# A change to a kernel

A Trainium2 kernel in Tile. Each change is traced through the code before it is run; then its result is given, and at the end why.

## The inputs

From the reference program:

~~~python
D_MODEL = 1024
BATCH = 1
SEQ = 2048
DEPTH = 1
DEC_BATCH = 8
DEC_SEQ = 8
PAST_LEN = 4096
PAGE_SIZE = 128
ATT_GROUPS = ((128, 1), (512, 4), (2048, 16))
N_GROUPS = 3
ATT_HEADS = 8
ATT_HEAD_DIM = 64
ATT_WIDTH = ATT_HEADS * ATT_HEAD_DIM
WIN_STEPS = 128
ATT_SCALE = ATT_HEAD_DIM ** -0.5
N_BUCKETS = 32
MAX_DISTANCE = 2048
N_BIAS_HEADS = N_GROUPS * ATT_HEADS
M_HEADS = 4
M_WIDTH = D_MODEL
M_V_DIM = M_WIDTH // M_HEADS
M_QK_DIM = M_V_DIM // 2
CONV_WIDTH = 4
M_CHUNK = 64
EPS = 1e-6
PROJ_SIZES = (N_GROUPS * ATT_WIDTH, N_GROUPS * ATT_WIDTH, N_GROUPS * ATT_WIDTH, ATT_WIDTH,
              M_WIDTH, M_WIDTH, M_WIDTH, M_HEADS, M_HEADS, D_MODEL, D_MODEL)
PROJ_WIDTH = sum(PROJ_SIZES)
kernel_name = "dilated_attn_mlstm_gated_hybrid_step"
~~~

The reference program's inputs, by name, type and shape:

~~~text
x_prompt: float32 [1, 2048, 1024]
x_sample: float32 [8, 8, 1024]
cache_kv_w128: float32 [1, 8, 128, 2, 8, 64]
cache_kv_w512: float32 [1, 8, 512, 2, 8, 64]
cache_kv_w2048: float32 [1, 8, 2048, 2, 8, 64]
state_conv: float32 [1, 8, 3, 1024]
state_C: float32 [1, 8, 4, 256, 128]
state_n: float32 [1, 8, 4, 128]
state_m: float32 [1, 8, 4]
c_prompt: float32 [1, 1024]
c_sample: float32 [8, 1024]
rel_table: float32 [32, 24]
norm_gain: float32 [1, 1024]
w_ada: float32 [1, 1024, 3072]
b_ada: float32 [1, 3072]
w_in: float32 [1, 1024, 10248]
b_if: float32 [1, 8]
conv_w: float32 [1, 4, 1024]
conv_b: float32 [1, 1024]
w_mq: float32 [1, 4, 256, 128]
w_mk: float32 [1, 4, 256, 128]
m_norm: float32 [1, 1024]
m_skip: float32 [1, 1024]
w_pa: float32 [1, 512, 1024]
w_pm: float32 [1, 1024, 1024]
w_out: float32 [1, 1024, 1024]
final_gain: float32 [1024]
~~~

## The kernel

This version passes the check below. Parts that the changes do not touch are left out, as marked.

~~~python
from itertools import chain, islice
from contextlib import ExitStack, contextmanager
import numpy as np
import concourse.bass as bass
import concourse.tile as tile
from concourse import mybir
from concourse._compat import with_exitstack
F32 = mybir.dt.float32
F16 = mybir.dt.float16
I32 = mybir.dt.int32
AF = mybir.ActivationFunctionType
OP = mybir.AluOpType
AX = mybir.AxisListType
PSUM = bass.MemoryType.PSUM
DRAM = bass.MemoryType.DRAM
P = 128
D = 1024
NKB = 8
# ... lines 19 to 38 left out
GN = 15
GS = (2, 5, 8)
# ... lines 41 to 94 left out
def trunk(ctx: ExitStack, tc: tile.TileContext, I, C, O, dbg=None, stop=None):
    nc = tc.nc
    dbg = dbg or {}
    const = ctx.enter_context(tc.tile_pool(name="const", bufs=1))
    small = ctx.enter_context(tc.tile_pool(name="small", bufs=4))
    dr = ctx.enter_context(tc.tile_pool(name="dr", bufs=1, space=DRAM))
    cur = {}
    def sbuf(name, bufs=1, side=None):
        return tc.tile_pool(name=name, bufs=bufs, side=side, reuse_waits="tile")
# ... lines 104 to 110 left out
    def pss():
        return bank("s")
    def pst():
        return bank("t")
    def pso():
        return bank("o")
    ident = const.tile([P, P], F32, name="ident")
    nc.sync.dma_start(ident, C["ident"])
    mhalf = const.tile([P, 32], F32, name="mhalf")
    nc.gpsimd.memset(mhalf, -0.5)
    def dview(t, off, ap):
        return bass.AP(tensor=t.tensor, offset=t.offset + off, ap=ap)
    eng = [0]
    def evac(out, in_, scale=None, which=None):
        eng[0] ^= 1
        w = eng[0] if which is None else which
        if w == 0:
            if scale is None:
# ... lines 129 to 131 left out
        else:
            if scale is None:
                nc.vector.tensor_copy(out, in_)
            else:
# ... lines 136 to 145 stand in the diff
        zpad[-1][1] = True
        return zpad[-1][0]
    def pow2_begin(mx, n):
        pt = pst()
        nc.tensor.transpose(pt[:, :P], mx, ident)
        for z in zpad:
            if z[0] is mx:
                z[1] = False
        zrow.append(zrow.pop(0))
        assert not zrow[-1][1]
        zrow[-1][1] = True
# ... lines 157 to 164 stand in the diff
        nc.tensor.matmul(pb[:, :n], lhsT=m1.to_broadcast([P, P]), rhs=ident[:, :n], start=True, stop=True)
        p2 = small.tile([P, n], F32, tag="p2", name="p2")
        nc.vector.tensor_scalar(p2.bitcast(I32), pb[:, :n].bitcast(I32), 0x7F800000, None, op0=OP.bitwise_and)
        nc.vector.tensor_scalar(p2, p2, floor, None, op0=OP.max)
        return p2
    def up_scale(p2, n, tag):
        s = small.tile([P, n], F32, tag=tag, name=tag)
# ... lines 172 to 177 stand in the diff
        with ExitStack() as es:
            for e in (nc.vector.engine, nc.scalar.engine):
                ins = next((i for i in reversed(traced) if i.engine == e), None)
                if ins is not None:
                    es.enter_context(tc.issue_after(ins))
            yield
    class Blocks:
        def __init__(self, blocks, xscale, floor=2.0 ** -100, tiles=None):
            self.n, self.xscale, self.floor = len(blocks), xscale, floor
            self.raws = []
            self.hl = None
            for ap in blocks:
                nk, nw = ap.shape[0] // P, ap.shape[1]
                if tiles:
                    r, self.hl = tiles
                else:
# ... lines 194 to 206 stand in the diff
            u = small.tile([P, self.n], F32, tag="wun", name="wun")
            nc.vector.tensor_scalar(u, p2, self.xscale, 2.0 ** -13, op0=OP.mult, op1=OP.mult)
# ... lines 209 to 217 stand in the diff
            for i, (r, nk, nw) in enumerate(self.raws):
                hl = self.hl or cur["w"].tile([P, 2, NKB, P], F16, tag="w", name="whl", bufs=8)
                hi, lo = hl[:, 0], hl[:, 1]
                rv, hv, lv = (x[:, :nk, :nw] for x in (r, hi, lo))
                nc.scalar.activation(hv, rv, AF.Copy, scale=s[:, i:i + 1])
                nc.vector.scalar_tensor_tensor(lv, rv, s[:, i:i + 1], hv, op0=OP.mult, op1=OP.subtract)
                out.append((hi, lo))
                if i + 1 < n:
                    yield
            self.raws = None
# ... lines 228 to 235 stand in the diff
                pass
        def get(self):
            return self.out
    def load_blocks(blocks, xscale, floor=2.0 ** -100):
        w = Blocks(blocks, xscale, floor)
        w.measure()
        w.split()
        return w.get()
    NA = 9
    ada = const.tile([P, 24, NA], F32, name="ada")
    gsc = const.tile([P, NKB, NA], F32, name="gsc")
    ssc = const.tile([P, NKB, NA], F32, name="ssc")
    inv_sh = const.tile([P, 1], F32, name="inv_sh")
    qk_e = const.tile([P, 3], F32, name="qk_e")
    id16 = const.tile([P, P], F16, name="id16")
    nc.vector.tensor_copy(id16, ident)
    cT = const.tile([P, NKB * NA + 32 - NA], F32, name="cT")
    nc.gpsimd.memset(cT[:, NKB * NA:], 0.0)
    sel = const.tile([P, NA], F32, name="sel")
# ... lines 255 to 257 left out
    bgT = const.tile([P, 32], F32, name="bgT")
# ... lines 259 to 267 left out
    def ada_pieces(wa, j0, nj, row):
        pr = pss()
        for k in range(2):
            for q in range(4):
                nc.tensor.matmul(pr[32 * q:32 * q + 32, :nj * P], lhsT=cT[:, (2 * q + k) * NA:(2 * q + k) * NA + 32], rhs=wa[:, 2 * q + k, :nj * P],
# ... lines 273 to 275 left out
        evac(row[:, :nj * P], pr[:, :nj * P], which=1 if nj > 1 else 0)
        yield 0
        pa = pst()
# ... lines 279 to 282 left out
    band_d = dr.tile([24, P, BANDL], F32, name="band_d")
# ... lines 284 to 290 left out
    with sbuf("setup", side="right") as su:
# ... lines 292 to 409 left out
        for g in range(3):
            pb = pst()
# ... lines 412 to 417 left out
        first.split(later=True)
# ... lines 419 to 431 left out
        mx = max_cols()
# ... lines 433 to 438 left out
        p2 = pn2[:, 0:1]
# ... lines 440 to 443 left out
        pn = pn2[:, 1:2]
# ... lines 445 to 449 left out
        gate_w = Blocks([w_in[:, IFO:IFO + 8]], inv_sh, tiles=(const.tile([P, NKB, 8], F32, name="wifr"),
                                                               const.tile([P, 2, NKB, 8], F16, name="wifh")))
# ... lines 452 to 470 left out
    if "h" in dbg:
        with tc.tile_pool(name="dbgp", bufs=2) as dp:
# ... lines 473 to 504 left out
        for _ in pieces:
            pass
    def weave(*streams):
        live = [[s[2] if len(s) > 2 else 0.0, k, s[0], s[1]] for k, s in enumerate(streams)]
# ... lines 509 to 537 left out
    def gates(arena):
        room = [[t, 0] for t in arena]
# ... lines 540 to 561 left out
        (wif,), _ = gate_w.get()
# ... lines 563 to 707 left out
    def gate_half(b, i, h, tg_tile, between=lambda ci: None, queue=nc.sync):
        k, j = h
        ws, u = b.get()
        u2 = small.tile([P, 1], F32, tag="u2g", name="u2g")
        nc.vector.tensor_scalar(u2, u[:, i:i + 1], 0.5, None, op0=OP.mult)
        for ci, (o, n) in enumerate(CH):
            pg = yield from proj_g(ws[i], ci)
# ... lines 715 to 721 left out
    early = {}
    a_d = dr.tile([4, P, NT], F32, name="a_d")
    zs_t = const.tile([P, 4, NS], F32, name="zs_t")
    qs_d = dr.tile([3, 4, P, NS], F32, name="qs_d")
    ks_d = dr.tile([3, 4, P, NS], F32, name="ks_d")
    vs_d = dr.tile([NS, 3, 512], F32, name="vs_d")
    amax = const.tile([P, 8], F32, name="amax")
# ... lines 729 to 738 left out
    def paced(after):
        pace = small.tile([P, 1], F32, tag="pace", name="pace")
        return nc.gpsimd.tensor_tensor(pace, after, after, op=OP.add).ins
    def shift_some(n, after):
        with tc.issue_after(paced(after)):
            for _ in range(min(n, len(shifts))):
                nc.gpsimd.dma_start(*shifts.pop())
    with sbuf("att") as at:
        def attn_load(hp, g):
            c0 = g * 512 + hp * P
            z = [w_in[:, ZAO + hp * P:ZAO + (hp + 1) * P]] if g == 2 else []
            return Blocks([w_in[:, QO + c0:QO + c0 + P], w_in[:, KO + c0:KO + c0 + P],
                           w_in[:, VO + c0:VO + c0 + P]] + z, inv_sh, WFLOOR)
# ... lines 752 to 758 stand in the diff
        H0, H1 = slice(0, 64), slice(64, P)
        units = [(hp, g) for hp in range(4) for g in range(3)]
        weights, U = {}, {}
        def begin(i):
            hp, g = units[i]
# ... lines 764 to 768 left out
            x["KS"] = at.tile([P, 2, SEQ], F16, tag="ks", bufs=2, name="KS")
            x["bias"] = bias = at.tile([P, 2, nblk * P], F32, tag=f"bias{nblk}", bufs=2, name="bias")
            for h in range(2):
                row = (g * 8 + hp * 2 + h) * P * BANDL
                nc.sync.dma_start(bias[:, h, :], dview(band_d, row + 383 - nblk * P, [[BANDL - 1, P], [1, nblk * P]]))
            x["iqk"] = iqk = small.tile([P, 4], F32, tag="iqk", name="iqk")
# ... lines 775 to 779 left out
            x["qks"] = at.tile([P, 2, NS], F32, tag="qks", bufs=2, name="qks")
            x["uq"] = uq = small.tile([P, 1], F32, tag="uq", name="uq")
            nc.vector.tensor_scalar(uq, u[:, 0:1], 0.125, None, op0=OP.mult)
        def src_of(i, pp):
            g = units[i][1]
# ... lines 785 to 789 left out
        def dst_of(i, t, ci):
            g = units[i][1]
            return t[:, CH[ci][0]:CH[ci][0] + 512] if g == 0 else by_group(t, g, ci)
        def q_proj(i, ci):
            x = U[i]
            if "QS" not in x:
                x["QS"] = at.tile([P, 2, SEQ], F16, tag="qs", bufs=2, name="QS")
            pp = yield from proj_g(x["w"][0], ci)
# ... lines 798 to 801 left out
        def k_proj(i, ci):
            x = U[i]
            pp = yield from proj_g(x["w"][1], ci)
# ... lines 805 to 808 left out
        def v_proj(i, ci):
            x = U[i]
            if units[i][1]:
                if "vT" not in x:
                    x["vT"] = at.tile([P, SEQ], F32, tag="og", bufs=3, name="vT")
                pp = yield from proj_g(x["w"][2], ci)
                evac(dst_of(i, x["vT"], ci), src_of(i, pp), x["u"][:, 2:3])
                x["ready"] = 4 * (ci == 3)
            else:
                pp = yield from proj_g(x["w"][2], ci)
                x["vc"][ci] = vc = at.tile([P, 512], F32, tag="th", bufs=1, name="vc")
                evac(vc, pp, x["u"][:, 2:3])
                x["ready"] = ci + 1
        def turns(i, most):
            hp, g = units[i]
            x = U[i]
            for _ in range(most):
# ... lines 826 to 828 left out
                if i:
                    need = 4 * t4 + 3 + (units[i - 1][1] == 0)
# ... lines 831 to 834 left out
                pv = pst()
                for j in range(4):
                    nc.tensor.transpose(pv[:, j * P:(j + 1) * P], tl(src, j), ident)
                x["v"][t4] = v = at.tile([P, 4, P], F32, tag="v", bufs=4, name="v")
# ... lines 839 to 847 left out
        def k_out(i):
            hp, g = units[i]
# ... lines 850 to 852 left out
            for qd in quads:
                pk = pst()
                for j, ti in enumerate(qd):
                    c0 = j * P
# ... lines 857 to 863 stand in the diff
                elif g == 1:
                    nc.sync.dma_start(kvo.rearrange("(i r) c -> i r c", r=4), kt)
                else:
                    nc.sync.dma_start(kvo.rearrange("(u s) c -> u s c", s=16)[:, qd[0]:qd[0] + 4, :], kt)
                yield 256 * len(qd)
        def new_kv(i):
            hp, g = units[i]
# ... lines 871 to 877 left out
            kvn = at.tile([NS, 2, P], F32, tag="kvn", bufs=1, name="kvn")
            evac(kvn[:, 1], pv[:NS, :P], x["u"][:NS, 2:3])
            nc.sync.dma_start(vs_d[:, g, hp * P:(hp + 1) * P], kvn[:, 1])
            pk = pst()
# ... lines 882 to 886 left out
        def prepare(i, step):
            def queued(pieces):
                while True:
                    with behind():
                        if next(pieces, 0) == 0:
                            return
                    yield
            if i + 1 == len(units):
                if not step:
                    yield from queued(early["g"].measure_pieces())
                    yield
                    yield from queued(early["x"].measure_pieces())
                else:
                    with behind():
                        early["g"].turn()
                    yield
                    with behind():
                        early["x"].turn()
                return
            ahead = weights[i + 1]
            if step:
                with behind():
                    ahead.turn()
                yield
                yield from queued(ahead.split_pieces())
# ... lines 912 to 914 left out
        def attn(i):
# ... lines 916 to 918 left out
            W = nblk * P
            x["nm"] = nm = at.tile([P, 2, 16], F32, tag="nm", bufs=2, name="nm")
            x["sm"] = sm = at.tile([P, 2, 16], F32, tag="sm", bufs=2, name="sm")
            pr, pTs = {}, {}
            def keys(ti):
                prev = nblk == 2 and (ti > 0 if g == 0 else ti % 4 > 0)
                return ti - 1 if prev else ti
            def scores(t2):
# ... lines 927 to 937 left out
                for ti, k0, a, b in tiles:
                    nk = b - a
                    pr[ti] = at.tile([P, 2, W], F32, tag="pr", bufs=2, name="pr")
# ... lines 941 to 946 left out
            def turn(ti):
                nb = ti + 1 - keys(ti)
                pT = pst()
                for h in range(2):
                    for b2 in range(nb):
                        nc.tensor.transpose(pT[:, (h * nb + b2) * P:(h * nb + b2 + 1) * P], pr[ti][:, h, b2 * P:(b2 + 1) * P], ident)
                del pr[ti]
                pTs[ti] = at.tile([P, 4, P], F32, tag="pTs", bufs=2, name="pTs")
                evac(pTs[ti][:, :2 * nb, :].rearrange("p a b -> p (a b)"), pT[:, :2 * nb * P])
# ... lines 956 to 1028 left out
                st = at.tile([P, 768], F32, tag="wb", bufs=4, name="st")[:32].rearrange("p (g k u) -> p g k u", g=3, k=2)
                wd = at.tile([P, 768], F32, tag="wb", bufs=4, name="wd")[:32].rearrange("p (k g u) -> p k g u", k=2, g=3)
# ... lines 1031 to 1053 left out
                    th = at.tile([P, 512], F32, tag="th", bufs=1, name="th")
# ... lines 1055 to 1063 left out
                    wb = at.tile([P, 768], F32, tag="wb", bufs=4, name="wb")
# ... lines 1065 to 1098 left out
        def sample_bias():
            row = P * BANDL
            for g in range(3):
                for t0, n in ([(0, 4), (4, 4)] if g == 1 else [(0, 8)]):
                    def part(col, w, first, step):
                        nc.gpsimd.dma_start(dview(sb_d, t0 * SBL + col, [[8 * SBL, 8], [SBL, n], [1, w]]),
                                            dview(band_d, 8 * g * row + first, [[row, 8], [step, n], [1, w]]))
# ... lines 1106 to 1110 left out
        def fill(i):
            hp, g = units[i]
            if i + 1 < len(units):
                weights[i + 1] = attn_load(*units[i + 1])
            else:
                early["g"], early["x"] = gate_load(halves[0:1]), x_load_m(0)
            begin(i)
            after = i > 1 and g == 1
            if after:
                yield 1
                yield from tail[0]()
            order = AORD[2 if after else 0 if g else 1]
            out = weighed = iter(())
            for step, f in enumerate(order):
                if f == "q" and after:
                    tail[1]()
                    tail[2]()
                for ci in range(5):
                    if f == "v" and ci == (4 if g else 3):
                        break
                    for k, cost in enumerate(dict(q=q_proj, k=k_proj, v=v_proj)[f](i, ci)):
                        yield cost
                        if k == 3 and f == "v" and not g:
                            yield from turns(i, 1)
                        if k == 5:
                            yield from islice(out, 1)
                        if k == PK and ci:
                            next(weighed, 0)
# ... lines 1139 to 1141 left out
                if step < 2:
                    weighed = prepare(i, step)
                    next(weighed, 0)
            yield from out
            yield from new_kv(i)
        tail = []
        def begin_combine(i):
# ... lines 1149 to 1167 stand in the diff
        def last_mix():
            for k, cost in enumerate(chain(tail[3](), tail[4]())):
                yield cost
# ... lines 1171 to 1176 stand in the diff
            k = len(tgs)
            if k == 0:
                tgs.append(at.tile([P, SEQ], F32, tag="qs", bufs=2, name="tg"))
                return tgs[0][:, 0:512]
            tgs.append(0)
            return tgs[0][:, k * 512:(k + 1) * 512] if k < 4 else at.tile([P, 512], F32, tag="th", bufs=1, name="th")
        def z_last():
            early["z"] = zo_load(0, "z")
            with behind():
                early["g"].split()
            for k, cost in enumerate(tail[0]()):
                yield cost
                if k == ZM:
                    with behind():
                        early["z"].measure()
                if k == ZM + 14:
                    with behind():
                        early["z"].turn()
        weights[0] = first
        weights[1] = attn_load(*units[1])
        begin(0)
        for ci in range(5):
# ... lines 1199 to 1208 left out
        for i, (hp, g) in enumerate(units):
            if g == 0:
                st_d = dr.tile([3, 2, 2, SEQ], F32, tag="st_d", bufs=2, name="st_d")
# ... lines 1212 to 1215 left out
            if i + 1 < len(units):
                streams.append((fill(i + 1), 24 * (3 * 2048 + 2 * NS) + 3072 + 1024 + (24 * NT if after else 0), 0))
            else:
                begin_combine(i)
                streams.append((z_last(), 24 * NT, ZLAG))
            if 1:
                if i == 0:
                    streams.append((gates([at.tile([P, SEQ], F32, tag="og", bufs=3, name="gat0"),
                                           at.tile([P, 768], F32, tag="wb", bufs=4, name="gat1"),
                                           at.tile([P, 768], F32, tag="wb", bufs=4, name="gat2"),
                                           at.tile([P, 512], F32, tag="th", bufs=1, name="gat3")]), GN, 0))
# ... lines 1227 to 1259 left out
    for tag, shape, bufs in (("hr", [P, 4, 257], 2), ("c0", [P, 4, 2, P], 2), ("c0T", [P, 4, 257], 1), ("zo", [P, 2, 512], 2),
                             ("qt", [P, 512], 2), ("wqk", [P, 2, 2, P], 2), ("xq", [P, 2, 515], 3), ("c2", [P, 2, 512], 3),
                             ("tmp", [P, 512], 4), ("mq", [P, 512], 2), ("mk", [P, 512], 2), ("ab", [P, 4, P], 2)):
# ... lines 1263 to 1271 left out
    heads = {}
# ... lines 1273 to 1276 left out
        heads[h] = dict(x=x_load_m(h) if h else early["x"], wqk=wqk)
    def begin_zo(h, k):
        heads[h][k] = zo_load(h, k) if h else early[k]
# ... lines 1280 to 1303 left out
        th = tmp()[:, :n]
        nc.scalar.activation(th, cv, AF.Tanh, scale=0.5)
        nc.vector.scalar_tensor_tensor(out, th, 1.0, cv, op0=OP.add, op1=OP.mult)
# ... lines 1307 to 1350 left out
        S["wb"] = wb = mw.tile([P, 512], F32, tag="wib", bufs=1, name="wib")
# ... lines 1352 to 1444 left out
    def cell(h, ci):
# ... lines 1446 to 1472 left out
        def output(j):
            first = ci == 0 and j == 0
            pn = pso()
# ... lines 1476 to 1503 left out
    def cell_s(h):
# ... lines 1505 to 1538 left out
        pn = bank("q")
        nc.tensor.matmul(pn[:NS, :257], lhsT=w, rhs=vs, start=True, stop=False)
        for b4 in range(2):
# ... lines 1542 to 1545 left out
            for b2 in range(2):
                pt = pst()
                for b in range(2):
                    for e in range(2):
                        nc.tensor.transpose(pt[:, (2 * b + e) * P:(2 * b + e + 1) * P], c0[:, 2 * b2 + b, e], ident)
                evac(c0T[:, 2 * b2:2 * b2 + 2, 0:256], pt.rearrange("p (b v) -> p b v", b=2))
# ... lines 1552 to 1555 left out
            for b in range(4):
                nc.tensor.matmul(pn[:NS, :257], lhsT=qm[:, 4 * b4 + b], rhs=c0T[:, b], start=False,
                                 stop=b4 == 1 and b == 3)
            for _ in range(4):
# ... lines 1560 to 1570 left out
        nc.scalar.activation(hr[:, 0], pn[:NS, :257], AF.Copy)
# ... lines 1572 to 1581 left out
        pT = pst()
# ... lines 1583 to 1590 left out
        return r
    st = {}
    cur["tags"] = list(PRE)
    begin_x(0)
    for k in "zo":
# ... lines 1596 to 1603 stand in the diff
    end_o(0)
    run(stage_x(0, 1))
    vas = [mc.tile([P, 257], F32, name=f"va{k}") for k in range(2)]
    for t in vas:
        nc.gpsimd.memset(t[:, 256:257], 1.0)
# ... lines 1609 to 1618 left out
    more, pend = dict(turned=iter(())), {}
    was = {}
    def ada_g(k):
# ... lines 1622 to 1624 left out
        yield from ada_pieces(was.pop(k), k, 1,
                              lambda: mw.tile([P, 2, 8, 11], F32, tag="xs", bufs=1, name="row").rearrange("p a b c -> p (a b c)"))
    def fill(c):
        h, ci = cells[c]
        nh = h + 1
# ... lines 1630 to 1632 left out
            shift_some(3, st[h, ci]["qt"][:, 0:1])
        if ci == 0 and nh < 4:
            begin_x(nh)
        if c == 12:
            for j in range(16, 16 + ADAA):
# ... lines 1638 to 1660 stand in the diff
            end_z(nh)
# ... lines 1662 to 1674 stand in the diff
            yield from stage_zo(*cells[c + 1])
        if ci == 0:
            yield from stage_zo(h, 4)
        if ci == 2 and nh < 4:
# ... lines 1679 to 1685 stand in the diff
            run(more["turned"])
            next(ahead)
# ... lines 1688 to 1694 stand in the diff
            pend[1] = gate_load(halves[2:4])
            def between(ci):
                if ci == 0:
# ... lines 1698 to 1711 stand in the diff
        for _ in range(after):
            yield 1
        for blk in range(2):
            turn_out(h, ci, blk)
            for _ in range(1 if blk else TG):
# ... lines 1717 to 1720 left out
    FX, FQ_, FZ = 2 * 8 * 3 * 512, 2 * 2 * 4 * 512, 4 * 8 * 3 * 512
    sample = None
    for c, (h, ci) in enumerate(cells):
        start = len(nc.cur_bb.bb.instructions)
        cost = (FX if c < 14 else 0) + (FQ_ + FZ if c < 15 else 0) + ((FX + FQ_ + FZ) // 8 if ci == 0 else 0)
        cost += 1024 * len(ADAC.get(c, ())) + (24 * NT if c == 15 else 0)
        if c < 15:
            streams = [(cell(h, ci), len(CELL)), (fill(c), cost)]
        else:
            streams = [(chain(cell(h, ci), side(c, END)), len(CELL) + END + 2), (fill(c), cost)]
# ... lines 1731 to 1734 left out
        if ci in (1, 2):
# ... lines 1736 to 1742 left out
        if stop == f"m{h}" and ci == 3:
            phm.close()
            return
    phm.close()
    if "mout" in dbg:
# ... lines 1748 to 1753 stand in the diff
    phs = ExitStack()
    sa = phs.enter_context(sbuf("sa"))
    caches = [I[f"cache_kv_w{w}"][0] for w in WIN]
    NR = (1, 4, 8)
    sbias = sa.tile([P, 432], F32, name="sbias")
    snew = sa.tile([P, 5, 16], F32, name="snew")
    nc.sync.dma_start(snew, C["snew"])
    sbl = sa.tile([P, SBL - 384], F32, name="sbl")
    for hp in range(4):
        for t, c0, c1 in ((sbias, 0, 384), (sbl, 384, SBL)):
            nc.sync.dma_start(t[32 * hp:32 * hp + 32, 0:c1 - c0], dview(sb_d, 16 * hp * SBL + c0, [[0, 2], [SBL, 16], [1, c1 - c0]]))
# ... lines 1765 to 1772 left out
    qs = sa.tile([P, 3, 4, NS], F32, name="qs")
    ks = sa.tile([P, 3, 4, NS], F32, name="ks")
    nc.sync.dma_start(qs, qs_d.rearrange("g h p t -> p g h t"))
    nc.sync.dma_start(ks, ks_d.rearrange("g h p t -> p g h t"))
    qn = sa.tile([P, 3, 4, 32], F32, name="qn")
    nc.gpsimd.memset(qn, 0.0)
    qm, pm = [], []
    for g in range(3):
        q_ = sa.tile([P, 2, 4, NR[g], 32], F32, name=f"qm{g}")
        nc.gpsimd.memset(q_, 0.0)
        qm.append(q_)
        p_ = sa.tile([P, 2, NR[g], 4, 32], F32, name=f"pm{g}")
        nc.gpsimd.memset(p_, 0.0)
        pm.append(p_)
    as_t = sa.tile([P, 4, NS], F32, name="as_t")
# ... lines 1788 to 1792 left out
    AHEAD = dict(kt=6, vt=9)
    ahead = {}
    for k, tag in enumerate(("kt", "vt")):
        ahead[tag] = ([(k, bp_, g, b2, r) for bp_ in range(4) for g in range(3) for b2 in range(2) for r in range(NR[g])], [])
    def cache_load(tag):
        todo, there = ahead[tag]
        if todo:
            k, bp_, g, b2, r = todo.pop(0)
            cv = caches[g][2 * bp_ + b2].rearrange("(i r) two h e -> two r i (h e)", r=DIL[g])
# ... lines 1802 to 1808 stand in the diff
                t0 = (2 * bp_ + b2) * 8
                c0 = b2 * 16 + h2 * 8
                nc.vector.tensor_copy(qn[p0:p0 + 64, :, :, c0:c0 + 8], qs[p0:p0 + 64, :, :, t0:t0 + 8])
                nc.vector.tensor_copy(qm[0][p0:p0 + 64, b2, :, 0, c0:c0 + 8], qs[p0:p0 + 64, 0, :, t0:t0 + 8])
                nc.vector.tensor_copy(sub(qm[1], p0, 64, b2 * 512 + c0, [[128, 4], [33, 4], [4, 2]]),
# ... lines 1814 to 1825 stand in the diff
                nc.tensor.matmul(pL[32 * hp:32 * hp + 32, g * P:(g + 1) * P], lhsT=qm[g][:, b2, hp, r, :],
                                 rhs=kT[:, hp * P:(hp + 1) * P], start=b2 == 0 and r == 0,
                                 stop=b2 == 1 and r == NR[g] - 1, skip_group_check=True)
        turned = []
        for g, b2, r in blocks:
            kt = ahead["kt"][1].pop(0)
            pk = pst()
            for hp in range(4):
                nc.tensor.transpose(pk[:, hp * P:(hp + 1) * P], kt[:, hp * P:(hp + 1) * P], ident)
            kT = sa.tile([P, 512], F32, tag="kT", bufs=4, name="kTs")
            evac(kT, pk)
            cache_load("kt")
            if bp_ == 0 and g == 2 and (b2 == 1 or r == 7):
                cache_load("vt")
            turned.append((kT, g, b2, r))
            if len(turned) > NL:
                for _ in range(NL):
                    logits(*turned.pop(0))
            yield KC
        yield 1
        for x in turned:
            logits(*x)
        for g in range(3):
# ... lines 1849 to 1854 stand in the diff
        nc.vector.tensor_tensor_reduce(pr, pL[:, :432], sbias, scale=-1.0, scalar=3.0e38, op0=OP.add, op1=OP.min, accum_out=ngm)
        nc.scalar.activation(pr, pr, AF.Exp, scale=-1.0, bias=ngm, accum_out=rsm)
        nc.vector.reciprocal(rsm, rsm)
        for _ in range(SW[0]):
            yield 1
        pT, pN = pss(), pss()
        for g in range(3):
            nc.tensor.transpose(pT[:, g * P:(g + 1) * P], pr[:, g * P:(g + 1) * P], ident)
            nc.tensor.transpose(pN[:16, g * P:(g + 1) * P], pr[:, 384 + 16 * g:400 + 16 * g], ident)
        pn = sa.tile([16, 3, P], F32, tag="pn", name="pn")
        nc.vector.tensor_copy(pn.rearrange("p a b -> p (a b)"), pN[:16, :384])
        for b2 in range(2):
            nc.vector.tensor_copy(sub(pm[0], 0, P, b2 * 128 + b2 * 16, [[32, 4], [1, 16]]),
                                  sub(pT, 0, P, b2 * 16, [[32, 4], [1, 16]]))
            for k in range(2):
                nc.vector.tensor_copy(sub(pm[1], 0, P, b2 * 512 + b2 * 16 + 4 * k, [[129, 4], [32, 4], [8, 2]]),
                                      sub(pT, 0, P, 128 + b2 * 16 + 4 * k, [[1, 4], [32, 4], [8, 2]]))
            nc.vector.tensor_copy(sub(pm[2], 0, P, b2 * 1024 + b2 * 16, [[129, 8], [32, 4], [8, 2]]),
# ... lines 1873 to 1878 stand in the diff
            for hp in range(4):
                nc.tensor.matmul(pO[32 * hp:32 * hp + 32, 0:P], lhsT=pm[g][:, b2, r, hp, :], rhs=vt[:, hp * P:(hp + 1) * P],
                                 start=i == 0, stop=False, skip_group_check=True)
            cache_load("vt")
            if i % NV == NV - 1:
                yield NV * VC
        yield len(blocks) % NV * VC
        for g in range(3):
            for hp in range(4):
                nc.tensor.matmul(pO[32 * hp:32 * hp + 32, 0:P], lhsT=pn[:, g, 32 * hp:32 * hp + 32],
                                 rhs=vn[:, g, hp * P:(hp + 1) * P], start=False, stop=g == 2, skip_group_check=True)
        ot = sa.tile([P, P], F32, tag="ot", name="ot")
        nc.vector.tensor_scalar(ot, pO[:, :P], rsm, None, op0=OP.mult)
        yield 1
        yield 1
        pX = pss()
        nc.tensor.transpose(pX[:, :P], ot, ident)
        for h2 in range(2):
            nc.vector.tensor_copy(as_t[64 * h2:64 * h2 + 64, :, 16 * bp_:16 * bp_ + 16].rearrange("p h (b t) -> p h b t", b=2),
                                  sub(pX, 64 * h2, 64, h2 * 8, [[32, 4], [16, 2], [1, 8]]))
    a3 = sa.tile([P, SEQ], F32, name="a3")
    def tg_tile():
        return gw.tile([P, 512], F32, tag="tg", bufs=4, name="tg")
    shift_some(len(shifts), pend[1].get()[1][:, 0:1])
    pend[3] = gate_load(halves[6:8])
    phf = ExitStack()
    F = {}
    def sample_end():
# ... lines 1907 to 1909 left out
        nc.vector.tensor_reduce(amax[:, 4:5], as_t, axis=AX.XY, op=OP.max, apply_absolute_value=True)
# ... lines 1911 to 1913 left out
        mx = max_cols()
        nc.vector.tensor_reduce(mx[:, 0:1], amax[:, 0:5], axis=AX.X, op=OP.max)
        nc.vector.tensor_reduce(mx[:, 1:2], mmax[:, 0:40], axis=AX.X, op=OP.max)
        m1 = pow2_begin(mx, 2)
        for _ in range(SW[2]):
            yield 1
        pam = pow2_end(m1, 2)
# ... lines 1921 to 1937 left out
    def f_measure(i):
        mx = max_cols()
        nc.vector.tensor_reduce(mx[:, 0:1], raws[i][0], axis=AX.XY, op=OP.max, apply_absolute_value=True)
        raws[i].append(mx)
    def f_turn(i):
        raws[i].append(pow2_begin(raws[i].pop(), 1))
# ... lines 1944 to 1950 stand in the diff
        nc.vector.tensor_scalar(u, p2.to_broadcast([P, n]), x, None, op0=OP.mult)
        hi, lo = (t[:, :, c * P:(c + n) * P] for t in F[nm_])
        nc.scalar.activation(hi, r, AF.Copy, scale=s)
        nc.vector.scalar_tensor_tensor(lo, r, s, hi, op0=OP.mult, op1=OP.subtract)
    def f_step(t):
        n = len(fblocks)
        with behind():
# ... lines 1958 to 1977 left out
    def f_steps():
        if t[0] < len(fblocks) + 4:
            f_step(t[0])
            t[0] += 1
            if t[0] == len(fblocks) + 4:
                with behind():
                    f_sample()
    def all_gates():
        for j in range(1, 8):
            for k in range(2):
                def between(ci):
# ... lines 1989 to 2000 stand in the diff
                        nc.sync.dma_start(a3, a_d[3, :, 0:SEQ])
# ... lines 2002 to 2019 stand in the diff
            yield whole * (FE - SF - SL) / (len(fblocks) + 4)
    whole = (4 * ((KC + VC) * 26 + 3 + SW[0] + SW[1]) + SW[2]) / SF
    start = len(nc.cur_bb.bb.instructions)
    weave((all_gates(), 14 * 24 * NT, 0), (all_samples(), whole, SL))
# ... lines 2024 to 2039 left out
    def gate_rows():
        nc.vector.tensor_copy(gsr.rearrange("p k (b t) -> p k b t", t=8), ada[:, 16:24, 1:NA, None].to_broadcast([P, NKB, 8, 8]))
        for k in range(2):
            pg, pg2 = pss(), pss()
# ... lines 2044 to 2069 left out
    def out_rows(ci, o, m, th, tlo, um, last=False):
# ... lines 2071 to 2077 left out
        for nh, cs in enumerate(cols):
# ... lines 2079 to 2093 left out
    for ci in (4, 0, 1, 2, 3):
# ... lines 2095 to 2101 left out
        for j in range(NKB):
            js = slice(j * P, (j + 1) * P)
            x = []
            for k, (hi, lo, nk, w) in enumerate(((ah, al, 4, F["wpa"]), (mh, ml, 8, F["wpm"]))):
# ... lines 2106 to 2110 left out
                pb = pmm()
# ... lines 2112 to 2123 left out
        mx = max_cols()
        nc.vector.tensor_reduce(mx[:, 0:1], gmx, axis=AX.X, op=OP.max)
        p2 = pow2_of(mx, 1)
# ... lines 2127 to 2166 left out
~~~

## The check

Each version is built for the chip and then run in the instruction-level simulator with its race detector on. The run must end, and the outputs must be finite and agree with the reference within bounds. A version can fail by a data race, a semaphore race, a deadlock, NaN or inf, wrong values, a read of memory that it has not written, or a refusal by the build. The simulator fills memory that was never written with NaN and refuses most reads of bytes that still belong to an earlier tile. Tile gives a tile its slot at its first write; tiles of one tag take their slots in the order in which the code first writes them, while other ready work may be reordered; a deadlock over slots is found when the kernel is built. The race detector takes semaphore waits and drains, with what follows from them, as order. Queue order serves between TensorE's matmuls and transposes, except in the row-tile case below; on another engine it does not order a compute instruction's write after an earlier compute instruction's read, whatever the distance. It also counts as data races, when nothing orders them, two engines on one PSUM bank and 32-partition quadrant, reads included; two matmuls from different row tiles of one tiling mode into one bank and quadrant; and two Pool instructions in which different Q7 cores both read or both write the same 16 partitions, the cores being counted from each operand's start partition. A wait on an engine's compute instruction covers its earlier compute instructions. Most reads of SBUF or PSUM bytes last written under another tensor's name are refused, padding included.

## Change 1, to the kernel above

~~~diff
--- before.py
+++ after.py
@@ -136,10 +136,17 @@
                 nc.vector.tensor_scalar(out, in_, scale, None, op0=OP.mult)
     def pow2_of(mx, n, floor=2.0 ** -100):
         return pow2_end(pow2_begin(mx, n), n, floor)
-    zpad = [[const.tile([P, P], F32, name=f"zpad{k}"), False] for k in range(4)]
+    zpad = []
     zrow = [[const.tile([P, 1], F32, name=f"zrow{k}"), False] for k in range(4)]
-    for t, _ in zpad + zrow:
+    for t, _ in zrow:
         nc.gpsimd.memset(t, 0.0)
+    def max_room():
+        zpad[:] = []
+        for k in range(2):
+            t = small.tile([P, 2, P], F32, tag="mb", bufs=2, name="zpad")
+            nc.gpsimd.memset(t, 0.0)
+            zpad.extend([t[:, j], False] for j in range(2))
+    max_room()
     def max_cols():
         zpad.append(zpad.pop(0))
         assert not zpad[-1][1]
@@ -157,8 +164,8 @@
         m1 = zrow[-1][0]
         nc.vector.tensor_reduce(m1[:n], pt[:n, :P], axis=AX.X, op=OP.max)
         return m1
-    def pow2_end(m1, n, floor=2.0 ** -100):
-        pb = pst()
+    def pow2_end(m1, n, floor=2.0 ** -100, room=pst):
+        pb = room()
         for z in zrow:
             if z[0] is m1:
                 z[1] = False
@@ -172,6 +179,19 @@
         nc.vector.reciprocal(s, p2)
         nc.vector.tensor_scalar(s, s, 2.0 ** 13, None, op0=OP.mult)
         return s
+    def max_begin(mx, n):
+        md = dr.tile([4, P], F32, tag="md", bufs=4, name="md")
+        nc.gpsimd.dma_start(dview(md, 0, [[1, P], [P, n]]), mx)
+        mb = small.tile([P, 2, P], F32, tag="mb", bufs=2, name="mb")
+        nc.gpsimd.dma_start(mb[:, :n], dview(md, 0, [[0, P], [P, n], [1, P]]))
+        return mb
+    def max_end(mb, n):
+        p2 = small.tile([P, n], F32, tag="p2", name="p2")
+        nc.vector.tensor_reduce(p2, mb[:, :n], axis=AX.X, op=OP.max)
+        return p2
+    def to_pow2(p2, floor=2.0 ** -100):
+        nc.vector.tensor_scalar(p2.bitcast(I32), p2.bitcast(I32), 0x7F800000, None, op0=OP.bitwise_and)
+        nc.vector.tensor_scalar(p2, p2, floor, None, op0=OP.max)
     @contextmanager
     def behind():
         traced = nc.cur_bb.bb.instructions
@@ -194,13 +214,16 @@
                     r = cur["w"].tile([P, NKB, P], F32, tag="w", name="wr", bufs=8)
                 nc.sync.dma_start(r[:, :nk, :nw], ap.rearrange("(k p) c -> p k c", p=P))
                 self.raws.append((r, nk, nw))
-        def measure_pieces(self):
+        def measure_pieces(self, dram=False):
             n = self.n
-            self.mx, self.m1 = max_cols(), None
+            self.mx = small.tile([P, n], F32, tag="mx", name="mx") if dram else max_cols()
+            self.m1 = self.mb = None
             for i, (r, nk, nw) in enumerate(self.raws):
                 nc.vector.tensor_reduce(self.mx[:, i:i + 1], r[:, :nk, :nw], axis=AX.XY, op=OP.max, apply_absolute_value=True)
                 if i + 1 < n:
                     yield
+            if dram:
+                self.mb = max_begin(self.mx, n)
         def turn(self):
             self.m1 = pow2_begin(self.mx, self.n)
         def unscale(self, p2):
@@ -209,9 +232,14 @@
             return u
         def split_pieces(self, later=False):
             n = self.n
-            if self.m1 is None:
-                self.turn()
-            self.p2 = p2 = pow2_end(self.m1, n, self.floor)
+            if self.mb is not None:
+                p2 = max_end(self.mb, n)
+                to_pow2(p2, self.floor)
+            else:
+                if self.m1 is None:
+                    self.turn()
+                p2 = pow2_end(self.m1, n, self.floor)
+            self.p2 = p2
             s = up_scale(p2, n, "wsc")
             u = None if later else self.unscale(p2)
             out = []
@@ -228,8 +256,8 @@
             self.out = out, u
         def finish(self):
             self.out = self.out[0], self.unscale(self.p2)
-        def measure(self):
-            for _ in self.measure_pieces():
+        def measure(self, dram=False):
+            for _ in self.measure_pieces(dram):
                 pass
         def split(self, later=False):
             for _ in self.split_pieces(later):
@@ -752,7 +780,7 @@
         def layout():
             for tag, shape, dt, bufs in (("ks", [P, 2, SEQ], F16, 2), ("qs", [P, 2, SEQ], F16, 2), ("th", [P, 512], F32, 1),
                                          ("qks", [P, 2, NS], F32, 2), ("v", [P, 4, P], F32, 4), ("bias2", [P, 2, 2 * P], F32, 2),
-                                         ("bias1", [P, 2, P], F32, 2), ("ktok", [P, 4, P], F32, 1), ("pr", [P, 2, 2 * P], F32, 2),
+                                         ("bias1", [P, 2, P], F32, 2), ("ktok", [P, 4, P], F32, 2), ("pr", [P, 2, 2 * P], F32, 2),
                                          ("pTs", [P, 4, P], F32, 2), ("kvn", [P, 2, P], F32, 1), ("wb", [P, 768], F32, 4),
                                          ("og", [P, SEQ], F32, 3)):
                 at.tile(shape, dt, tag=tag, bufs=bufs, name="lay_" + tag)
@@ -857,7 +885,7 @@
                     for k in range(2):
                         nc.tensor.matmul(pk[:, c0:c0 + P], lhsT=tl(x["KS"][:, k], ti), rhs=id16, start=k == 0, stop=k == 1,
                                          skip_group_check=True)
-                kt = at.tile([P, 4, P], F32, tag="ktok", bufs=1, name="ktok")
+                kt = at.tile([P, 4, P], F32, tag="ktok", bufs=2, name="ktok")
                 evac(kt[:, :len(qd), :].rearrange("p a b -> p (a b)"), pk[:, :len(qd) * P], x["iqk"][:, 1:2])
                 if g == 0:
                     nc.sync.dma_start(kvo, kt[:, 0, :])
@@ -1149,19 +1177,20 @@
             x = U[i]
             wt_d = dr.tile([2, 16, 3, P], F32, tag="wt_d", bufs=2, name="wt_d")
             tail[:] = attn_combine(units[i][0], [U[i - k] for k in (2, 1, 0)], x["w"][3], x["u"][:, 3:4], stores[i], wt_d)
-        def combine(i):
-            begin_combine(i)
-            yield from tail[3]()
-            yield from tail[4]()
         def late(i, st_d):
             statistics(i, st_d)
             if units[i][1] == 2:
-                yield from combine(i)
+                begin_combine(i)
+                yield from tail[3]()
             yield 1
             if i + 1 < len(units):
                 if units[i + 1][1] == 0:
                     for cost in v_proj(i + 1, 3):
                         yield 0.25
+            if units[i][1] == 2:
+                for cost in tail[4]():
+                    yield 1.5 * cost
+            if i + 1 < len(units):
                 yield 1
                 for _ in turns(i + 1, 4):
                     yield 1
@@ -1171,6 +1200,8 @@
                 if k == OM:
                     with behind():
                         early["o"].measure()
+            with behind():
+                early["o"].turn()
             tail[1]()
         tgs = []
         def gate_tile():
@@ -1596,8 +1627,6 @@
         begin_zo(0, k)
     run(stage_x(0, 0))
     end_z(0)
-    with behind():
-        early["o"].turn()
     run(stage_z(0, 0))
     with behind():
         early["o"].split()
@@ -1638,23 +1667,18 @@
                 was[j] = ada_load(j)
         if ci == 1 and nh < 4:
             with behind():
-                heads[nh]["x"].measure()
-        if ci == 3 and nh < 4:
-            with behind():
-                heads[nh]["o"].turn()
-        if c == 14:
-            with behind():
-                more["gb"].turn()
+                heads[nh]["x"].measure(True)
         if ci == 0:
             yield from stage_x(h, 4)
         if c + 2 < 16:
             yield from stage_x(*cells[c + 2])
         if ci == 1 and nh < 4:
             with behind():
-                heads[nh]["x"].turn()
+                heads[nh]["x"].split()
+            begin_zo(nh, "z")
         if ci == 2 and nh < 4:
             with behind():
-                heads[nh]["z"].measure()
+                heads[nh]["z"].measure(True)
         if ci == 3 and nh < 4:
             with behind():
                 heads[nh]["o"].split()
@@ -1662,13 +1686,6 @@
             end_o(nh)
         if c + 1 < 16:
             yield from stage_qk(*cells[c + 1])
-        if ci == 1 and nh < 4:
-            with behind():
-                heads[nh]["x"].split()
-            begin_zo(nh, "z")
-        if ci == 2 and nh < 4:
-            with behind():
-                heads[nh]["z"].turn()
         if ci == 0:
             yield from stage_qk(h, 4)
         if c + 1 < 16:
@@ -1679,7 +1696,7 @@
             begin_zo(nh, "o")
             with behind():
                 heads[nh]["z"].split()
-                heads[nh]["o"].measure()
+                heads[nh]["o"].measure(True)
         for k in ADAC.get(c, ()):
             ahead = ada_g(k)
             yield next(ahead)
@@ -1688,7 +1705,7 @@
             more["turned"] = ahead
         if c == 13:
             more["gb"] = gate_load(halves[1:2])
-            more["gb"].measure()
+            more["gb"].measure(True)
         if c == 14:
             more["gb"].split()
         if c == 15:
@@ -1698,14 +1715,10 @@
                     run(more["turned"])
                 with behind():
                     if ci == 0:
-                        pend[1].measure()
-                    if ci == 1:
-                        pend[1].turn()
+                        pend[1].measure(True)
                     if ci == 2:
                         pend[1].split()
                         pend[2] = gate_load(halves[4:6])
-                    if ci == 4:
-                        pend[2].measure()
             yield from gate_half(more["gb"], 0, halves[1], tmp, between)
     def side(c, after):
         h, ci = cells[c]
@@ -1748,6 +1761,7 @@
         nc.sync.dma_start(dbg["mout"], m_d)
     if stop == "m":
         return
+    max_room()
     phg = ExitStack()
     phase(phg, "g", dict(mm=3, s=2, t=2, o=1))
     gw = phg.enter_context(sbuf("gw", 2))
@@ -1802,7 +1816,7 @@
             t = sa.tile([P, 512], F32, tag=tag, bufs=AHEAD[tag], name=tag)
             nc.sync.dma_start(t, cv[k, r])
             there.append(t)
-    def sample_pair(bp_):
+    def sample_keys(bp_, pL):
         for h2 in range(2):
             p0 = 64 * h2
             for b2 in range(2):
@@ -1814,12 +1828,9 @@
                                       sub(qs, p0, 64, 4 * NS + t0, [[NS, 4], [1, 4], [4, 2]]))
                 nc.vector.tensor_copy(sub(qm[2], p0, 64, b2 * 1024 + c0, [[256, 4], [33, 8]]),
                                       sub(qs, p0, 64, 8 * NS + t0, [[NS, 4], [1, 8]]))
-        vn = sa.tile([16, 3, 512], F32, tag="vn", name="vn")
-        nc.sync.dma_start(vn, vs_d[16 * bp_:16 * bp_ + 16])
         if bp_ == 0:
             for _ in range(AHEAD["kt"] - 1):
                 cache_load("kt")
-        pL = pss()
         blocks = [(g, b2, r) for g in range(3) for b2 in range(2) for r in range(NR[g])]
         def logits(kT, g, b2, r):
             for hp in range(4):
@@ -1849,6 +1860,7 @@
             for hp in range(4):
                 nc.tensor.matmul(pL[32 * hp:32 * hp + 32, 384 + 16 * g:400 + 16 * g], lhsT=qn[:, g, hp, :],
                                  rhs=ks[:, g, hp, 16 * bp_:16 * bp_ + 16], start=True, stop=True, skip_group_check=True)
+    def sample_soft(bp_, pL):
         pr = sa.tile([P, 432], F32, tag="spr", name="spr")
         ngm = sa.tile([P, 1], F32, tag="sngm", name="sngm")
         rsm = sa.tile([P, 1], F32, tag="srsm", name="srsm")
@@ -1873,6 +1885,11 @@
                                   sub(pT, 0, P, 256 + b2 * 16, [[1, 8], [32, 4], [8, 2]]))
         for _ in range(SW[1]):
             yield 1
+        return pn, rsm
+    def sample_values(bp_, pn, rsm):
+        vn = sa.tile([16, 3, 512], F32, tag="vn", name="vn")
+        nc.sync.dma_start(vn, vs_d[16 * bp_:16 * bp_ + 16])
+        blocks = [(g, b2, r) for g in range(3) for b2 in range(2) for r in range(NR[g])]
         pO = pso()
         for i, (g, b2, r) in enumerate(blocks):
             vt = ahead["vt"][1].pop(0)
@@ -1944,7 +1961,7 @@
     def f_split(i):
         nm_, c, n = fblocks[i]
         r, m1 = raws.pop(i)
-        p2 = pow2_end(m1, 1)
+        p2 = pow2_end(m1, 1, room=pss)
         s = up_scale(p2, 1, "wsc")
         u = F[nm_ + "u"][:, c:c + n]
         x = {"wpa": F["isc"][:, 0:1], "wpm": F["isc"][:, 1:2], "wou": 2.0 ** -13}[nm_]
@@ -1989,12 +2006,15 @@
                     at = 5 * k + ci
                     if j == 1 and at == 0:
                         with behind():
+                            pend[2].measure()
+                    if j == 1 and at == 1:
+                        with behind():
                             pend[2].turn()
-                    if j == 1 and at == 1:
+                    if j == 1 and at == 3:
                         with behind():
                             pend[2].split()
                             pend[3].measure()
-                    if j < 6 and at == GS[0] - 2 + 3 * (j == 1):
+                    if j < 6 and at == GS[0] - 2 + 5 * (j == 1):
                         with behind():
                             pend[j + 2].turn()
                     if j == 1 and at == 2:
@@ -2002,18 +2022,25 @@
                     if j == 1 and at == 4:
                         with behind():
                             nc.vector.tensor_reduce(amax[:, 3:4], a3, axis=AX.X, op=OP.max, apply_absolute_value=True)
-                    if j < 6 and at == GS[0] + 2 * (j == 1):
+                    if j < 6 and at == GS[0] + 4 * (j == 1):
                         with behind():
                             pend[j + 2].split()
-                    if j < 5 and at == GS[1]:
+                    if j < 5 and at == GS[1] + (j == 1):
                         pend[j + 3] = gate_load(halves[2 * j + 6:2 * j + 8])
                     if j < 5 and at == GS[2]:
                         with behind():
                             pend[j + 3].measure()
                 yield from gate_half(pend[j], k, halves[2 * j + k], tg_tile, between, nc.gpsimd)
     def all_samples():
+        values = iter(())
         for bp_ in range(4):
-            yield from sample_pair(bp_)
+            pL = pss()
+            keys = sample_keys(bp_, pL)
+            for cost in keys:
+                yield cost + next(values, 0)
+            yield from values
+            values = sample_values(bp_, *(yield from sample_soft(bp_, pL)))
+        yield from values
         yield from sample_end()
         for _ in range(len(fblocks) + 4):
             f_steps()
~~~

### Trace

1. Hunks in order.
 - `zpad` moves from four `const` tiles to views of two `small` tiles, tag "mb", bufs=2. `max_room()` re-creates them.
 - `pow2_end` gains `room=pst`.
 - `max_begin`/`max_end`/`to_pow2` are new: DRAM tag "md" (bufs=4), SBUF tags "mb" and, in `measure_pieces`, "mx", shared tag "p2".
 - `Blocks` gains `dram` and `self.mb`.
 - "ktok" goes from 1 to 2 slots.
 - `late` puts `v_proj(i + 1, 3)` between `tail[3]` and `tail[4]`.
 - `early["o"].turn()` moves into `last_mix`.
 - The mLSTM `fill` uses `measure(True)`, loses its turns, and brings `x.split` and `begin_zo(nh, "z")` earlier.
 - `pend[2].measure()` moves to the gate phase, after a second `max_room()`.
 - `sample_pair` becomes keys, soft and values. `f_split` uses bank "s". The j == 1 gate times shift.

2. Space. `zpad` was 4 x 512 = 2048 bytes per partition; two [P, 2, P] F32 tiles are 2 x 1024 = 2048. "ktok" adds 128 x 4 x 4 = 2048 bytes. "mx" adds four slots of at most two floats, before padding. The printed `at` tags sum to 98 KiB (ks 16, qs 16, th 2, qks 1, v 8, bias 4 + 2, ktok 4, pr 4, pTs 4, kvn 1, wb 12, og 24), and "w" adds 32 KiB. The resident activation tiles are left out, so the total cannot be formed. This stays a small risk.

3. Do the DRAM round trip's bytes agree? `dview(md, 0, [[1, P], [P, n]])` puts mx[p, j] at element p + 128j. The read `[[0, P], [P, n], [1, P]]` gives every partition elements 128j..128j+127. For n = 2 it writes 0..255 and reads 0..255; for n = 1 it is 0..127. `max_end` reduces `mb[:, :n]` only, so nothing unwritten is read. Each destination element is named once; the repeat is on the source, which the Trainium skill's DMA page allows. The write's last DRAM dim is strided, which that page calls one descriptor per element: slow, and 256 descriptors at most. Both DMAs are on Pool, and queue order would not order them, but both go through the tracked tile `md`, so a completion wait stands between them.

4. Are values the same? The old path transposed the columns, took the row maximum, broadcast it by matmul, masked with 0x7F800000 and floored. The new one takes the maximum of the same 128 non-negative numbers on each partition, then applies the same mask and floor. `p2` is updated in place at equal addresses on one engine, and Tile places the waits. VectorE reads SBUF only here. `up_scale` and `unscale` still take a [P, n] `p2`.

5. Does n exceed the two rows of "mb"? Gate loads name `halves[1:2]` and `halves[2:4]`, so n is 1 or 2. Heads use weights for 256 channels (the `xq` tile is [P, 2, 515], `zo` is [P, 2, 512]), which is two 128-column blocks. `x_load_m` and `zo_load` are left out; what is printed fits two.

6. "mb" slots: does any old `zpad` view get used after a later "mb" tile takes its slot? That could be a slot cycle. The first `max_begin` is at c = 1. Printed non-DRAM users before it: setup, attention prefetches, `early["g"]`, `early["x"]`, `early["z"]`, `early["o"]`. Of these, the one turn that read a `zpad` after attention was `early["o"].turn()`, and it now stands in `last_mix`, before `tail[1]()`. In the mLSTM cells x, z, o, `gb` and `pend[1]` all use `measure(True)`; `pend[2].measure()` has left c = 15. The second `max_room()` stands before every printed later `max_cols`. No printed line uses a stale view.

7. Live "mb" tiles between the two rooms. ci 1: x measured, then split. ci 2: z measured, z split, then o measured. ci 3: o split. c = 13: gb measured, c = 14 split. c = 15: `pend[1]` measured at ci 0 and split at ci 2. At most one is held at a time, against two slots. The second `max_room` memsets wait for `pend[1]`'s reduction, which is earlier code.

8. `z[0] is mx`: the list stores the object `t[:, j]`, and `max_cols` returns that same object, so the flag clears. The memset covers all of [P, 2, P], so the transpose of a whole view reads no NaN.

9. `zrow` during the prefetch: g, x, z, o are turned. `early["g"].split()` runs at the start of `z_last`, before z's turn, so x, z and o hold at most three of four rows. The ring then points at g's row, which is free. `early["o"].turn()` needs `mx`, set at k == OM in the preceding loop. OM is left out; the preceding `measure` was already needed by the removed turn.

10. Split of the new x at ci == 1. "w" holds x, z, o of head h (6 tiles) and the new raws (2): all 8. The new hi/lo need x(h)'s two. The last use is `stage_x(*cells[c + 2])`, which at ci 1 is (h, 3), and it is written before the split. The split then frees two raws, which `begin_zo(nh, "z")` takes. Only `stage_qk` moves across, and it is not the owner of the awaited slots.

11. `late`. Could `tail[4]` need a "th" slot held by `vc` of chunk 3, whose transposes come later in `turns(i + 1, 4)`? "th" has bufs=1. The body holding `th = at.tile(...)` is left out as to which tail function it belongs to. `tail[0]` is the projection with cost 24 * NT, where a tanh temporary would fit, but the printed lines do not decide. Even if it is in `tail[4]`, the transposes of `vc` do not consume `tail[4]`'s results by themselves; a cycle would need bank "t" behind that tile as well. This remains the main open doubt. `v_proj` itself takes no "og" slot: unit i + 1 has g == 0 and `v_proj` writes only `vc`.

12. Samples. For pair 0, keys run alone, then soft, then `values` is created. For pair 1, `next(values, 0)` interleaves values(0) with keys(1). Is `pm`, `pn` or `rsm` overwritten early? They are written only in `sample_soft(1)`, and `yield from values` exhausts values(0) first. `qm` and `qn` are written in keys(1) and read only by keys. `vn` (one slot) is next loaded in values(1), after values(0) ends. The last pair is drained before `sample_end`, so `as_t` is complete.

13. Cache queues: kt and vt lists are popped in order by one consumer each. vt gets 9 loads at pair 0 (r = 7 of b2 0 plus eight of b2 1), equal to its bufs of 9; each later load follows a pop and its matmuls.

14. Bank "s", two slots: pL(1) may be live while pX(0) is taken; that is two. pT(1) needs pX(0)'s slot, whose copies are already in the code; pN(1) needs pL(1)'s, whose reader (the reduction) comes earlier. Bank "o" has one pO at a time. `f_split` takes "s" only after `sample_end`, when no pL remains. Interleaved pL and pO groups are in different banks, so one's `first_mm` cannot clear the other's bits, by the Trainium skill's PSUM page.

15. Gates at j = 1: `pend[2]` measure 0, turn 1, split 3; `pend[3]` measure 3, turn 2 - 2 + 5 = 5, split 2 + 4 = 6; `pend[4]` load 5 + 1 = 6 after that split, measure 8. At j = 2, `pend[4]` turns at 0 and splits at 2. "w": hl1 2 + raw2 2 + raw3 2 + hl2 2 = 8; then 6; split of `pend[3]` 8; then 6; load 8. It fits. `pend[2]` is ready before j = 2.

16. Weighing. No step yields a certain fault. The riskiest new access is the reuse of `zpad`'s slots by "mb", closed by the moved `early["o"].turn()`, the moved `pend[2].measure()` and the second `max_room()`. Remaining doubts are a slot cycle on "th" in `late`, first in rank, and the 2 KiB for "ktok". The forecast is a pass.

Verdict before the run: it passes the check (chance of passing: 76 in 100).

### Result

The version deadlocked.

~~~text
DeadlockException: Deadlock detected!
Tile bias_6600 (needed by I-6601, InstDMACopy from kernel.py::801) is waiting for a slot of tag 'bias2' of pool 'att' (bufs=2); all of that tag's slots are held by bias_3711, bias_4500.
Tile bias_11443 (needed by I-11444, InstDMACopy from kernel.py::801) is waiting for a slot of tag 'bias1' of pool 'att' (bufs=2); all of that tag's slots are held by bias_5685, bias_8564.
Tile th_4659 (needed by I-4660, InstActivation from kernel.py::1083) is waiting for a slot of tag 'th' (without tag= or offset=, a tile's tag is its name) of pool 'att' (bufs=1); all of that tag's slots are held by vc_4630.
Tile ps_mm_4735 (needed by I-4736, InstMatmult from kernel.py::513) is waiting for a slot of tag 'mm' of pool 'ps_a' (bufs=3); all of that tag's slots are held by ps_mm_4614, ps_mm_4662, ps_mm_4706.
Tile wb_4680 (needed by I-4681, InstDMACopy from kernel.py::1094) is waiting for a slot of tag 'wb' (without tag= or offset=, a tile's tag is its name) of pool 'att' (bufs=4); all of that tag's slots are held by wb_4632, wb_4635, wb_4638, wb_4641.
If the tiles on a line above must be live at the same time, raise bufs= for their tag or give some of them another tag.
  line 2190, in kernel: with tile.TileContext(nc) as tc:
~~~

## Trying a fix

Step 11 left this open. `th_4659` cannot take the one "th" slot, because `vc_4630` holds it. `late` now writes `v_proj(i + 1, 3)` before `tail[4]`, while the transposes that free `vc` stay in `turns(i + 1, 4)`, after it. The numbers suggest the waiting `th` is in the z projection `tail[0]`, woven in from `fill`: `ps_mm_4662` follows it at once, and `ps_mm_4735` then finds all three "mm" banks held. "wb" stalls too, so `tail[4]` stops. Likely TensorE keeps its written order here, and the matmul that waits for `ps_mm_4735` stands ahead of the `vc` transposes. The "bias" lines are followers. A repair can let `vc` of chunk 3 wait without holding "th". "ktok" has equal size and two slots. Chunks 0 to 2 are not written in `late` and can stay.

~~~diff
--- before.py
+++ after.py
@@ -845,5 +845,6 @@
             else:
                 pp = yield from proj_g(x["w"][2], ci)
-                x["vc"][ci] = vc = at.tile([P, 512], F32, tag="th", bufs=1, name="vc")
+                tag, bufs = ("ktok", 2) if ci == 3 else ("th", 1)
+                x["vc"][ci] = vc = at.tile([P, 512], F32, tag=tag, bufs=bufs, name="vc")
                 evac(vc, pp, x["u"][:, 2:3])
                 x["ready"] = ci + 1
~~~

`th` no longer waits for chunk 3's `vc`, so the z projection and `tail[4]` can finish and TensorE can reach the `vc` transposes. Space is unchanged: 4 x 128 and 512 floats are equal. While `vc` holds one "ktok" slot, `kt` tiles take the other and free it by their own stores. The main risk is a second cycle in left-out lines, or a memory limit or race that the deadlock hid. Chance of passing: 75 in 100.

The patched version passed the check.

The run confirms that taking chunk 3's `vc` out of tag "th" removes the deadlock; no chip ran the patched version. It does not confirm the chain through the "mm" banks and TensorE's order, nor that `th` sits in `tail[0]`: those guess at left-out lines. That chunks 0 to 2 are transposed before `late` writes chunk 3 also rests on left-out lines. The patch cures the fault and keeps the order in `late`. It gives up part of the second "ktok" slot, which `k_out` shares with `vc` while that waits.

## Why change 1 failed

The deciding rule, from the check's text and the message, is that a tile takes its slot at its first write, in code order within a tag. Before the change, `combine(i)` ended before `v_proj`, so nothing in `late` but a bare `yield 1` stood between the write of `vc` and `turns(i + 1, 4)`. In the changed version `tail[4]` stands there too, and `th_4659`, which comes after `vc_4630` in the tag, must wait until those later transposes have read it. With chunk 3 in "ktok", the waiting `vc` stays out of the order of tag "th".

On a chip. The build stops while the instructions are being ordered, so no program exists and nothing reaches a chip.

The trace in hindsight. Step 11 went wrong. It found the right tag and kept the doubt open, but played it down with "the transposes of `vc` do not consume `tail[4]`'s results by themselves; a cycle would need bank "t" behind that tile as well". Independence of the reader was taken as enough. It never weighed the stream woven beside `late`.

`fill` has `if after:` and under it `yield from tail[0]()`. Step 11 itself thought a tanh temporary would fit there, yet followed only the `tail[4]` case.

The printed order `v_proj(i + 1, 3)`, `tail[4]()`, `turns(i + 1, 4)` with `bufs=1` already showed one slot held across a whole combine stage.

Step 16 ranked this doubt first and still forecast a pass. Its other doubt, the 2 KiB for "ktok", did not come true: the patched version keeps both slots and passes. The tags that step 2 lists do sum to 98 KiB, but the list leaves out the printed `at` tags "nm" and "sm", each two slots of 128 bytes per partition. Step 13's nine loads recount correctly.

To carry over. When a change moves a stage between the writer and the last reader of a tile in a tag whose slots can all be held by then (here there is only one), list every claimant of that tag in the moved stage and in the streams woven beside it. Do not count on an independent reader being scheduled ahead.
